# A change to a kernel

A Trainium2 kernel in Tile. Each change is traced through the code before it is run; then its result is given, and at the end why.

## The inputs

From the reference program:

~~~python
D_MODEL = 1024
BATCH = 1
SEQ = 256
DEPTH = 2
N_MIXERS = 2
HEAD_DIM = 64
N_HEADS = D_MODEL // HEAD_DIM
N_RWKV = (DEPTH + 1) // 2
N_MOBA = DEPTH // 2
DECAY_LORA = max(32, int(round(1.8 * D_MODEL ** 0.5 / 32)) * 32)
AAA_LORA = max(32, int(round(1.8 * D_MODEL ** 0.5 / 32)) * 32)
GATE_LORA = max(32, int(round(0.6 * D_MODEL ** 0.8 / 32)) * 32)
GN_EPS = HEAD_DIM * 1e-5
MOBA_BLOCK = 256
MOBA_TOPK = 3
Q_CHUNK = 128
ROPE_THETA = 10000.0
D_FF = -(-8 * D_MODEL // (3 * 256)) * 256
ALPHA = (2 * DEPTH) ** 0.25
BETA = (8 * DEPTH) ** -0.25
LN_EPS = 1e-5
kernel_name = 'rwkv7_moba_deepnorm_hybrid'
_drawn_inputs = setup_inputs
def setup_inputs(seed: int = 0) -> dict:
    key = jax.random.key(seed)
    ks = iter(jax.random.split(key, 32))
    C, H, N, F = D_MODEL, N_HEADS, HEAD_DIM, D_FF
    nrm = lambda shape, s: jax.random.normal(next(ks), shape, jnp.float32) * s
    return {
        'x': nrm((BATCH, SEQ, C), 1.0),
        'rwkv_mu': jax.random.uniform(next(ks), (N_RWKV, 6, C), jnp.float32),
        'rwkv_w_rkv': nrm((N_RWKV, 3, C, C), C ** -0.5),
        'rwkv_w0': jax.random.uniform(next(ks), (N_RWKV, C), jnp.float32, -5.0, 0.5),
        'rwkv_w1': nrm((N_RWKV, C, DECAY_LORA), C ** -0.5),
        'rwkv_w2': nrm((N_RWKV, DECAY_LORA, C), 0.5 * DECAY_LORA ** -0.5),
        'rwkv_a0': nrm((N_RWKV, C), 0.1),
        'rwkv_a1': nrm((N_RWKV, C, AAA_LORA), C ** -0.5),
        'rwkv_a2': nrm((N_RWKV, AAA_LORA, C), 0.5 * AAA_LORA ** -0.5),
        'rwkv_g1': nrm((N_RWKV, C, GATE_LORA), C ** -0.5),
        'rwkv_g2': nrm((N_RWKV, GATE_LORA, C), GATE_LORA ** -0.5),
        'rwkv_k_k': 0.85 + nrm((N_RWKV, C), 0.05),
        'rwkv_k_a': 1.0 + nrm((N_RWKV, C), 0.05),
        'rwkv_r_k': nrm((N_RWKV, H, N), 0.1),
        'rwkv_gn_g': 1.0 + nrm((N_RWKV, C), 0.05),
        'rwkv_gn_b': nrm((N_RWKV, C), 0.02),
        'rwkv_w_o': nrm((N_RWKV, C, C), BETA * C ** -0.5),
        'moba_w_qkv': nrm((N_MOBA, C, 3 * C), C ** -0.5),
        'moba_w_o': nrm((N_MOBA, C, C), BETA * C ** -0.5),
        'ffn_w_in': nrm((DEPTH, C, 2 * F), C ** -0.5),
        'ffn_w_down': nrm((DEPTH, F, C), BETA * F ** -0.5),
        'ln_mix_g': 1.0 + nrm((DEPTH, C), 0.05),
        'ln_mix_b': nrm((DEPTH, C), 0.02),
        'ln_ffn_g': 1.0 + nrm((DEPTH, C), 0.05),
        'ln_ffn_b': nrm((DEPTH, C), 0.02),
    }
def setup_inputs(seed=0):
    import zlib
    import numpy as np
    out = dict(_drawn_inputs(seed))
    spreads = {}
    factors = {'rwkv_w1': 8.0,
     'rwkv_w2': 8.0,
     'rwkv_a0': 6.288,
     'rwkv_k_k': 8.0,
     'rwkv_k_a': 5.326,
     'rwkv_gn_g': 6.049,
     'rwkv_gn_b': 8.0}
    for name, (base, spread) in spreads.items():
        noise = np.random.default_rng([zlib.crc32(name.encode()), seed]).standard_normal(out[name].shape)
        drawn = base * np.exp(spread * noise) if base else spread * noise
        out[name] = __import__('jax').numpy.asarray(drawn.astype(out[name].dtype))
    for name, factor in factors.items():
        out[name] = (out[name] * factor).astype(out[name].dtype)
    return out
~~~

## The kernel

This version passes the check below. Parts that the changes do not touch are left out, as marked.

~~~python
import math
from contextlib import ExitStack
import concourse.bass as bass
import concourse.tile as tile
from concourse import mybir
from concourse._compat import with_exitstack
F32 = mybir.dt.float32
F32R = mybir.dt.float32r
AF = mybir.ActivationFunctionType
ALU = mybir.AluOpType
AX = mybir.AxisListType
PSUM = bass.MemoryType.PSUM
D = 1024
T = 256
H = 16
HD = 64
KT = D // 128
FF = 2816
NJ = FF // 128
C = 64
NC = T // C
# ... lines 22 to 26 left out
HALF = (slice(0, 64), slice(64, 128))
# ... lines 28 to 48 left out
LATE = 0.93
# ... lines 50 to 59 left out
MIXR = 'dve'
# ... lines 61 to 65 left out
LD = {}
# ... lines 67 to 86 left out
class Stream:
# ... lines 88 to 91 left out
        self.wp, self.slot, self.specs, self.I, self.gates = wp, slot, specs, I, gates
        self.nl = self.nu = 0
        self.raw, self.sp, self.freed, self.done, self.ring = {}, {}, {}, {}, []
# ... lines 95 to 159 left out
    def get(self, name):
# ... lines 161 to 165 left out
        self.freed.setdefault(n - 1, self.done[n - 1])
# ... lines 167 to 170 left out
class Clock:
# ... lines 172 to 175 left out
        self.columns = {}
# ... lines 177 to 206 left out
    def charge(self, eng, op, args, kw):
# ... lines 208 to 214 left out
        if op == "dma_start":
            eng, cost, late = "DMA", 1.456 * out.partition_size() * n / 131072, LATE
        elif eng == "PE":
# ... lines 218 to 221 left out
            elif aps[2].dtype == F32R and n >= 256:
# ... lines 223 to 226 left out
        elif eng == "DVE":
            cost, late = 0.068 + n / (1920.0 if op == "tensor_scalar" and not psum else 960.0) * (6 if op == "reciprocal" else 1), 0.128
            cost += 0.0625 * sum(x.free_size() == 1 for x in srcs if n > 1)
        elif eng == "ACT":
            cost, late = (0.05 if psum else 0.094) + n / 1200.0 + 0.094 * (len(aps) - 2), 0.131
            fn = [x for x in args if not hasattr(x, "ap") and x in TABLES]
            if fn and self.table not in TABLES[fn[0]]:
                self.table = TABLES[fn[0]][0]
                self.free[eng] = self.free.get(eng, 0.0) + 1.283
        else:
            cost, late = (0.036 + 0.0009 * n if op == "memset" else 0.15 + 0.0021 * n), 0.155
        if eng == "DMA":
            issue = max(self.queue, self.floor + 0.1)
            self.queue = issue + (0.475 if n >= 1024 or n <= 104 else 0.65)
            start = max(self.free[eng], issue + 1.1)
        else:
            start = max(self.free.get(eng, 0.0), self.floor, self.ready(*srcs))
        if eng == "PE":
# ... lines 245 to 251 left out
        self.free[eng] = start + cost
        for x in [out] + ([kw["accum_out"]] if "accum_out" in kw else []):
            self.write(x, start + cost + late)
class Engine:
    def __init__(self, tc, eng, name, clk):
        self.tc, self.eng, self.name, self.clk, self.last, self.held = tc, eng, name, clk, None, None
    def __getattr__(self, op):
        f = getattr(self.eng, op)
# ... lines 260 to 274 left out
class Issue:
    def __init__(self, clk):
        self.clk, self.now, self.parts, self.n = clk, 0.0, [], 0
    def add(self, rank, gen, thin=False):
        self.parts.append([rank, self.n, 0.0, gen, self.clk.floor, thin])
        self.n += 1
    def reach(self, ev, *aps):
        ev.t = max(self.now, self.clk.ready(*aps))
    def idle(self, eng):
        return lambda: self.clk.free.get(eng, 0.0) - AHEAD
    def after(self, aps, fn, *args, rank=0):
        def part():
            yield aps
            fn(*args)
        self.add(rank, part())
# ... lines 290 to 297 left out
    def run(self):
        while self.parts:
            self.now = max(self.now, self.clk.free.get("PE", 0.0))
            known = [(t, p) for t, p in ((self.when(p[2]), p) for p in self.parts) if t is not None]
            self.now = max(self.now, min(t for t, _ in known))
# ... lines 303 to 310 left out
def weight_specs(a):
    assert FIRST <= LAG <= min(TAIL)
    specs = []
    def s1(name, key, idx, kind="split", cols=128):
        specs.append((name, kind, KT, cols, 128, a[key][idx]))
# ... lines 316 to 328 left out
    for p in range(KT):
# ... lines 330 to 333 left out
        if p == SELAT:
            specs.append(("sel", "cast", KT, 128, 48, a["selT"]))
    for p in range(KT):
# ... lines 337 to 347 left out
    for n, cb in enumerate((0, 2, 4, 1, 3, 5)):
# ... lines 349 to 355 left out
def trunk(ctx, tc, a, out):
    nc = tc.nc
    clk = Clock()
    act, dve, pool = Engine(tc, nc.scalar, "ACT", clk), Engine(tc, nc.vector, "DVE", clk), Engine(tc, nc.gpsimd, "POOL", clk)
    pe, sync = Engine(tc, nc.tensor, "PE", clk), Engine(tc, nc.sync, "SP", clk)
    const = ctx.enter_context(tc.tile_pool(name="const", bufs=1))
    wp = ctx.enter_context(tc.tile_pool(name="wp", bufs=2))
    sm = ctx.enter_context(tc.tile_pool(name="sm", bufs=2))
# ... lines 364 to 371 stand in the diff
        return f"{s}{uid[0]}"
    def bank(name):
        return pp.tile([128, 512], F32, tag="ps", name=nm(name))
    def slot(shape, name, dtype=F32):
# ... lines 376 to 381 stand in the diff
    E = {}
    def ev(name):
        return E.setdefault(name, Event())
    W = Stream((sync, act, dve, pool), wp, slot, weight_specs(a), I, {"wo0": ev(GW), **({"qkv": ev(f"hs0{NJ - 1 - GQ}")} if GQ >= 0 else {})})
    for i in range(2):
        at = [n for n, x in enumerate(W.specs) if x[0] == f"in{i}"][0]
        nxt = [n for n in range(at + 2 * FIRST, len(W.specs)) if W.specs[n][1] == "split"]
        for n in range(2 * FIRST):
            W.hold[nxt[n]] = ev(f"held{i}{n}")
    def mm(ps, lhsT, rhs, start, stop, **kw):
        pe.matmul(ps, lhsT, rhs, start=start, stop=stop, **kw)
    def tr(ps, src):
        pe.transpose(ps, src, ident)
    def table(fn, after):
        t = sm.tile([128, 1], F32, tag="tbl", name=nm("tbl"))
        act.activation(t, after, fn, bias=eps_ln, scale=0.0)
# ... lines 398 to 404 left out
    xT = [slot([4, T + 1], "xT") for _ in range(2)]
    for q in range(2):
        pool.memset(xT[q][:, :, 0:1], 0.0)
    w1a1 = slot([KT, 128], "w1a1")
# ... lines 409 to 419 left out
    ident, mask, scanm = cst[:, 0:128], cst[:, 128:256], cst[:, 256:512]
# ... lines 421 to 423 left out
    dve.tensor_scalar(ommu, vec[:, 0:48], -1.0, 1.0, ALU.mult, ALU.add)
    omka = const.tile([128, 8], F32, name="omka")
    dve.tensor_scalar(omka, vec[:, KA:KA + 8], -1.0, 1.0, ALU.mult, ALU.add)
    selrk = const.tile([128, KT, 2], F32, name="selrk")
    def pieces(new=slot):
        return [(new([4, T], "xhi", F32R), new([4, T], "xlo", F32R)) for _ in range(2)]
    def wide_pieces():
        return [slot([2, 2, T], "xw", F32R) for _ in range(4)]
    def split(hi, lo, src, done=None, eng=dve):
        yield src
        act.copy(out=hi, in_=src)
        yield hi
        eng.tensor_tensor(lo, src, hi.bitcast(F32), ALU.subtract)
        if done is not None:
            done()
    def count(n, fn):
        left = [n]
        def call():
            left[0] -= 1
            if left[0] == 0:
                fn()
        return call
    def c4(x):
        return x.rearrange("p a (c t) -> p a c t", c=NC)
# ... lines 448 to 451 left out
    def mm_s1(ps, w, xs, name=None):
        n = 0
        for k in range(KT):
# ... lines 455 to 457 left out
            for ww, xx in ((w[0], xh), (w[1], xh), (w[0], xl)):
                mm(ps, ww[:, k, :], xx[:, k % 4, :], start=(n == 0), stop=(n == 3 * KT - 1))
# ... lines 460 to 462 left out
    def mm_wide(ps, w, xs):
        for k in range(KT):
            x = xs[k // 2][:, k % 2].rearrange("p a t -> p (a t)")
            mm(ps, w[0][:, k, :], x, start=(k == 0), stop=(k == KT - 1), skip_group_check=True)
            mm(ps[:, :T], w[1][:, k, :], x[:, :T], start=False, stop=(k == KT - 1), skip_group_check=True)
            if k % 4 == 3:
                yield 0.0
    def mm_s2(ps, w, xs, k0, half, first, last):
        n = 0
        for kk in range(2):
            xh, xl = xs[(k0 + kk) // 4]
            k = (k0 + kk) % 4
            for ww, xx in ((w[0], xh), (w[1], xh), (w[0], xl)):
                mm(ps, xx[:, k, TOK[half]], ww[:, kk, :], start=(first and n == 0), stop=(last and n == 5))
# ... lines 477 to 484 left out
    def turn(src, q, name):
        ps = bank(name)
# ... lines 487 to 489 left out
    def layer_norm(hps, x, gb, cuts, done):
        g, b = gb
        st = sm.tile([128, 3, 6], F32, tag="lnst", name=nm("lnst"))
        for n, sl in enumerate(cuts):
            h = hps[n][:, :sl.stop - sl.start]
            yield h
            dve.scalar_tensor_tensor(x[:, sl], x[:, sl], ALPHA, h, ALU.mult, ALU.add)
            dve.bn_stats(st[:, n, :], x[:, sl])
        mv = sm.tile([128, 2], F32, tag="lnmv", name=nm("lnmv"))
        dve.bn_aggr(mv, st[:, :len(cuts), :])
        rs = sm.tile([128, 1], F32, tag="lnrs", name=nm("lnrs"))
        yield mv
        act.activation(rs, mv[:, 1:2], AF.Sqrt, bias=eps_ln, scale=1.0)
        dve.scalar_tensor_tensor(x[:, :512], x[:, :512], mv[:, 0:1], g[:, :512], ALU.subtract, ALU.mult)
        yield rs
        dve.reciprocal(rs, rs)
        for cb in range(2):
            sl = slice(cb * 512, cb * 512 + 512)
            if cb == 1:
                dve.scalar_tensor_tensor(x[:, sl], x[:, sl], mv[:, 0:1], g[:, sl], ALU.subtract, ALU.mult)
            dve.scalar_tensor_tensor(x[:, sl], x[:, sl], rs, b[:, sl], ALU.mult, ALU.add)
            done(cb)
            yield 0.0
    def norm_and_turn(ev_in, hps, x, gb, xs, half, done, cuts):
# ... lines 514 to 519 left out
        fin = count(2 * m, lambda: I.reach(done, *(x[1] for x in parts)))
        def turned(q):
            def part():
                yield x[:, q * 512:(q + 1) * 512]
                v = turn(x, q, "tr")
                for n in range(m):
                    I.add(1, split(*parts[q * m + n], v[:, n * 4 // m:(n + 1) * 4 // m, :], done=fin))
# ... lines 527 to 529 left out
    xx = [slot([4, T], "xx") for _ in range(2)]
# ... lines 531 to 536 left out
    def mix(rank, name, n, new=None, first=False, eng=dve):
        xs = mixed[name] = pieces(new) if new is not None else [slot([4, T], "mix") for _ in range(2)]
        left = count(4, lambda: I.reach(ev(name), *(p for x in xs for p in (x if new is not None else (x,)))))
        def fin(u):
            I.reach(ev(f"{name}{u}"), *(x[:, (u % 2) * 2:(u % 2) * 2 + 2, :] for x in (xs[u // 2] if new is not None else xs[u // 2:u // 2 + 1])))
            left()
        def part(u):
            q, o = u // 2, (u % 2) * 2
            m = half_slot("mx") if new is not None else xs[q][:, o:o + 2, :]
            mus = [vec[:, MU + n * 8 + u * 2 + k:MU + n * 8 + u * 2 + k + 1] for k in range(2)]
            x0, x1, d = xT[q][:, o:o + 2, 0:T], xT[q][:, o:o + 2, 1:T + 1], xx[q][:, o:o + 2, :]
            yield x1
            if first:
                for k in range(2):
                    i = n * 8 + u * 2 + k
                    act.activation(m[:, k, :], x1[:, k, :], AF.Copy, scale=ommu[:, i:i + 1])
                yield m
                for k in range(2):
                    dve.scalar_tensor_tensor(m[:, k, :], x0[:, k, :], mus[k], m[:, k, :], ALU.mult, ALU.add)
            else:
                yield ev("xx")
                if eng is dve:
                    yield I.idle("DVE")
                if eng is pool:
                    i = MU + n * 8 + u * 2
                    pool.tensor_tensor(m, d, vec[:, i:i + 2, None].to_broadcast([128, 2, T]), ALU.mult)
                    pool.tensor_tensor(m, m, x1, ALU.add)
                else:
                    for k in range(2):
                        dve.scalar_tensor_tensor(m[:, k, :], d[:, k, :], mus[k], x1[:, k, :], ALU.mult, ALU.add)
            if first:
                raws[u] = m
                I.reach(ev(f"mx{u}"), m)
            if new is not None:
                yield from split(xs[q][0][:, o:o + 2, :], xs[q][1][:, o:o + 2, :], m, eng=on("x" + name))
            fin(u)
        for u in range(4):
            I.add(rank, part(u))
    av, Ev = [slot([4, T], "a") for _ in range(2)], [slot([4, T], "E") for _ in range(2)]
    G, Gi = [slot([4, NC, C + 1], "G") for _ in range(2)], Ev
    GC = const.tile([128, KT, NC], F32, name="GC")
    def lora():
        ps = bank("lora")[:, :T]
        for k in range(KT):
# ... lines 581 to 583 left out
            mm(ps, w1a1[:, k, :], xT[k // 4][:, k % 4, 1:T + 1], start=(k == 0), stop=False)
        yield ev("xx")
        mw = slot([KT, 128], "mw")
        for o, i in ((0, MU + 8), (64, MU + 32)):
            pool.tensor_tensor(mw[:, :, o:o + 64], w1a1[:, :, o:o + 64],
                               vec[:, i:i + KT, None].to_broadcast([128, KT, 64]), ALU.mult)
        for k in range(KT):
            yield mw[:, k, :]
            yield xx[k // 4][:, k % 4, :]
            mm(ps, mw[:, k, :], xx[k // 4][:, k % 4, :], start=False, stop=(k == KT - 1))
        I.add(1, gate(0, ps))
        I.add(1, gate(1, ps))
    def gate(n, ps):
        hr = sm.tile([128, T], F32R, tag="lr", name=nm("lr"))
        yield ps
        if n == 0:
            src = sm.tile([128, T], F32, tag="lf", name=nm("lf"), bufs=1)
            for h in HALF:
                act.activation(src[h], ps[:64], AF.Tanh)
            yield src
            act.copy(out=hr, in_=src)
        else:
            src = ps
            for h in HALF:
                act.copy(out=hr[h], in_=ps[64:])
        yield hr
        dve.tensor_tensor(hr[64:], src[64:], hr[64:].bitcast(F32), ALU.subtract)
        lst, col, done = ((Ev, W0, "w"), (av, A0, "a"))[n]
        def sigmoid(u, ps):
# ... lines 613 to 616 left out
            if u % 2 == 1:
                I.reach(ev(f"{done}{u // 2}"), lst[u // 2])
# ... lines 619 to 621 left out
        for u in range(4):
            zp = bank("z")
            for j in range(2):
                p = u * 2 + j
                zj, cols = zp[:, j * T:(j + 1) * T], slice(p * 128, (p + 1) * 128)
                mm(zj, hi[:, cols], hr, True, False)
                mm(zj, lo[:, cols], hr, False, True)
            I.after(zp, sigmoid, u, zp)
            yield 0.0
    def decays(g):
# ... lines 632 to 635 left out
        for p in range(4):
            dve.tensor_tensor_scan(Ev[g][:, p, :], scanm, Ev[g][:, p, :], 0.0, ALU.mult, ALU.add)
        yield ev("a1")
        yield Ev[g]
        act.activation(G[g][:, :, :, 1:C + 1], c4(Ev[g]), AF.Exp, scale=-DEC)
# ... lines 641 to 643 left out
        pool.tensor_copy(GC[:, g * 4:g * 4 + 4, :], G[g][:, :, :, C])
    kg, kkr = [slot([4, T], "k") for _ in range(2)], [slot([4, T], "kkr") for _ in range(2)]
    AR = [slot([2, NC, 2, C], "AR") for _ in range(4)]
    nsq, ksrc = [], {}
    def norms(u):
        g, o = u // 2, (u % 2) * 2
        yield ev(f"kk{u}")
        if not nsq:
            nsq.append(bank("ss"))
        sq = half_slot("sq")
        if "sq" in OFF:
            pool.tensor_tensor(sq, kkr[g][:, o:o + 2, :], kkr[g][:, o:o + 2, :], ALU.mult)
# ... lines 656 to 658 left out
        for hf in range(2):
            for j in range(2):
                h = hf * 16 + (u * 2 + j) * 2
                mm(nsq[0][:, h:h + 2], sq[:, j, TOK[hf]], sel2, True, True)
# ... lines 663 to 665 left out
    def rnorms():
# ... lines 667 to 673 left out
        ps = bank("rnT")
# ... lines 675 to 679 left out
        act.copy(out=rnT[:16], in_=ps[:16, :T])
# ... lines 681 to 683 left out
    def weigh(u):
# ... lines 685 to 689 left out
        for j in range(2):
            p = u * 2 + j
            on("ka").tensor_scalar(w[:, j, :], av[g][:, o + j, :], vec[:, KA + p:KA + p + 1], omka[:, p:p + 1],
                              ALU.mult, ALU.add)
        for j, x in enumerate(ksrc[u]):
            js = slice(0, 2) if len(ksrc[u]) == 1 else j
            dve.tensor_tensor(kg[g][:, o:o + 2, :][:, js], x, w[:, js], ALU.mult)
        I.reach(ev(f"ka{u}"), kg[g][:, o:o + 2, :])
        yield ev(f"G{g}")
        yield I.idle("DVE")
        for hp in range(2):
            r = HALF[hp]
            on(f"kb{hp}").tensor_tensor(KB[u][r, :, :, hp, :], c4(kg[g][r, o:o + 2, :]), c4(Gi[g][r, o:o + 2, :]), ALU.mult)
# ... lines 703 to 709 stand in the diff
    rk = {}
    def keys(q):
        g, o = q // 2, (q % 2) * 2
        yield ev("rn")
        rb = bank("rb")
        for j in range(2):
            mm(rb[:, j * T:(j + 1) * T], lora2[2][0][:, q * 2 + j, :], rnT, True, True)
        kk = kkr[g][:, o:o + 2, :]
        yield rb
        dve.tensor_tensor(kk, kk, a2(rb), ALU.mult)
        yield ev(f"G{g}")
        for j in range(2):
            dve.scalar_tensor_tensor(AR[q][:, j, :, 0, :], kkr[g][:, o + j, :].rearrange("p (c t) -> p c t", c=NC),
                                     -1.0, G[g][:, o + j, :, 0:C], ALU.mult, ALU.mult)
        yield ev(f"kd{q}")
        for hp in range(2):
            r = HALF[hp]
            on(f"kk{hp}").tensor_tensor(KB[q][r, :, :, 1 - hp, :], c4(kkr[g][r, o:o + 2, :]), c4(av[g][r, o:o + 2, :]), ALU.mult)
        I.reach(ev(f"kb{q}"), KB[q], AR[q][:, :, :, 0, :])
    def receptance(q, ps):
        g, o = q // 2, (q % 2) * 2
        yield ps
        yield ev(f"G{g}")
        r = a2(ps)
        dve.tensor_tensor(AR[q][:, :, :, 1, :], c4(r), G[g][:, o:o + 2, :, 1:C + 1], ALU.mult)
        I.reach(ev(f"ar{q}"), AR[q][:, :, :, 1, :])
        yield ev(f"ka{q}")
        yield I.idle("DVE")
# ... lines 738 to 767 stand in the diff
            act.copy(out=BKt[q][:, j].rearrange("p a c t -> p c a t"), in_=ps.rearrange("p (c a t) -> p c a t", c=NC, a=2))
        I.add(6, stacked(q))
        for j in range(2):
            ps = bank("bkt")
            for c in range(NC):
                tr(ps[:, c * 128:(c + 1) * 128], KB[q][:, j, c].rearrange("p o t -> p (o t)"))
            I.after(ps, done, j, ps)
            yield 0.0
    AZ = {}
    def stacked(q):
        yield ev(f"sc{q}")
        yield BKt[q]
        yield ev(AZW)
# ... lines 781 to 787 stand in the diff
        I.reach(ev(f"AZ{q}"), AZ[q][:, :, :, 1:])
    def bonus_sums():
        ps = bank("bonus")
        for q in range(4):
            yield ev(f"rk{q}")
            for hf in range(2):
                for j in range(2):
                    p = q * 2 + j
                    mm(ps[:, hf * 16 + p * 2:hf * 16 + p * 2 + 2], rk[q][:, j, TOK[hf]], selrk[:, p, :], True, True)
        yield ps[:, :32]
        act.copy(out=sb, in_=ps[:, :32].rearrange("p (a h) -> p a h", a=2))
        I.reach(ev("sb"), sb)
    def blk(hp, d, d2):
        r = 64 * (1 - hp) + 32 * d
        return SCh[r:r + 32, hp, :, 32 * d2:32 * d2 + 32]
    def inverse():
        LT, TT, TN = slot([32, 32], "LT"), slot([32, 32], "TT"), slot([32, 32], "TN")
        tmp = sm.tile([128, 256], F32, tag="tmp", name="tmp", bufs=1)
# ... lines 806 to 808 left out
        for q in range(4):
            yield ev(f"ld{q}")
        yield I.idle("DVE")
        dve.transpose(LT.rearrange("p s t -> p t s"), LD.rearrange("s h t -> s t h"))
        yield I.idle("DVE")
        for j in range(31):
            n, m = j + 1, 31 - j
            c = 0 if n <= 8 or not SPLITR else 8 if n <= 16 else 16
            for step in range(2):
                for r0, r1 in ((0, c), (c, n)) if c else ((0, n),):
                    t3 = tmp[:, r0 * m:r1 * m].rearrange("p (a b) -> p a b", a=r1 - r0)
                    if step == 0:
                        dve.tensor_tensor(t3, LT[:, j:j + 1, j + 1:].to_broadcast([128, r1 - r0, m]),
                                          TT[:, r0:r1, j:j + 1].to_broadcast([128, r1 - r0, m]), ALU.mult)
# ... lines 823 to 825 left out
        nps, tps = [bank("n1") for _ in range(2)], [bank("t21") for _ in range(2)]
        for hp in range(2):
            I.add(4, merge(hp, TN, nps, tps), True)
        dve.transpose(TN.rearrange("t h s -> t s h"), TT)
        for hp in range(2):
            I.reach(ev(f"TN{hp}"), TN)
        yield I.idle("DVE")
        dve.transpose(LD.rearrange("s h t -> s t h"), TT.rearrange("p s t -> p t s"))
        for hp in range(2):
            I.reach(ev(f"back1{hp}"), LD)
        yield I.idle("DVE")
        for d in (1, 0):
            for hp in range(2):
                r = 64 * (1 - hp) + 32 * d
                dve.tensor_copy(out=blk(hp, d, d), in_=LD[r:r + 32])
                yield I.idle("DVE")
        I.reach(ev("back"), SC)
    ready = count(4, lambda: I.reach(ev("T"), SC))
    def merge(hp, TN, nps, tps):
# ... lines 845 to 848 left out
        for q, hs in parts:
            for i in range(16):
                mm(nps[q][hi, i * 32:(i + 1) * 32], blk(hp, 0, 1)[:, q * 16 + i, :], TN[lo, q * 16 + i, :], True, True)
            I.after(nps[q][hi], lambda q, hs: act.copy(out=TN[hi, hs, :], in_=nps[q][hi].rearrange("p (h s) -> p h s", h=16)), q, hs)
        yield from fill(FILLI[hp])
        yield ev(f"back1{hp}")
        def done(q, hs):
            act.copy(out=blk(hp, 0, 1)[:, hs, :], in_=tps[q][lo].rearrange("p (h s) -> p h s", h=16))
            ready()
        for q, hs in parts:
            yield TN[hi, hs, :]
            for i in range(16):
                mm(tps[q][lo, i * 32:(i + 1) * 32], TN[hi, q * 16 + i, :], LD[hi, q * 16 + i, :], True, True)
            I.after(tps[q][lo], done, q, hs)
        yield from fill(FILLI[2 + hp])
    vt = [slot([D], "v") for _ in range(2)]
    UV = [slot([2, KT, HD], "UV") for _ in range(NC)]
    yt = [slot([H, HD], "y") for _ in range(2)]
    filled = [0]
    def fill(n=1):
        for _ in range(n):
# ... lines 870 to 875 left out
    def recurrence():
        S, zs, sp, fins = [None, None], [None, None], [None, None], {}
        group = [(f, i, f * 4 + i, slice(i * 64, (i + 1) * 64)) for f in range(2) for i in range(4)]
        def each(f):
            for i in range(4):
                for hp in range(2):
                    yield i, f * 4 + i, slice(i * 64, (i + 1) * 64), hp, HALF[hp], HALF[1 - hp]
        def z_done(f, z):
            zs[f] = sm.tile([128, 4, HD], F32, tag="zs", name=nm("zs"))
            act.copy(out=zs[f], in_=z[:, :256].rearrange("p (h d) -> p h d", h=4))
            I.reach(ev(f"zs{f}"), zs[f])
        def step_z(f, c):
            if c > 0:
                yield ev(f"AZ{2 * f + 1}")
                yield UV[c][:, :, f * 4:f * 4 + 4, :]
# ... lines 891 to 897 stand in the diff
            I.after(z[:, :256], z_done, f, z)
        def u_done(f, c, u):
            for hp, cp in ((0, dve.tensor_copy), (1, act.copy)):
                ur = HALF[1 - hp]
                cp(out=UV[c][ur, hp, f * 4:f * 4 + 4, :], in_=u[ur, :256].rearrange("p (h d) -> p h d", h=4))
            I.reach(ev(f"u{f}"), UV[c][:, :, f * 4:f * 4 + 4, :])
        def step_u(f, c):
# ... lines 905 to 911 stand in the diff
            Sn = sm.tile([128, 4, HD], F32, tag=f"S{f}", name=nm("S"))
            sv = s[:, :256].rearrange("p (a d) -> p a d", a=4)
            gc = GC[:, f * 4:f * 4 + 4, c:c + 1].to_broadcast([128, 4, HD])
            if c > 0:
                dve.tensor_tensor(Sn, sv, S[f], ALU.add)
                sv = Sn
            for hp in range(2):
                vr, ur = HALF[hp], HALF[1 - hp]
                dve.tensor_tensor(UV[c + 1][ur, hp, f * 4:f * 4 + 4, :], sv[vr], gc[vr], ALU.mult)
            (dve if c == 0 else pool).tensor_tensor(Sn, sv, gc, ALU.mult)
            S[f] = Sn
            I.reach(ev(f"S{f}"), UV[c + 1][:, :, f * 4:f * 4 + 4, :])
        def step_s(f, c):
            yield ev(f"u{f}")
            s = bank("s")
            for i, p, ds, hp, vr, ur in each(f):
                mm(s[vr, ds], BKt[p // 2][:, p % 2, hp, c, :], UV[c][:, hp, p, :], True, True)
            E[f"S{f}"] = Event()
            I.after(s[:, :256], s_done, f, c, s)
        def y_done(f, c, y):
            y3 = yt[c // 2].rearrange("p (h a) d -> p a h d", a=2)
            for hp in range(2):
                act.copy(out=y3[HALF[c % 2], hp, f * 4:f * 4 + 4], in_=y[HALF[hp], :256].rearrange("p (h d) -> p h d", h=4))
# ... lines 935 to 940 stand in the diff
            if c > 0:
                for i, p, ds, hp, vr, ur in each(f):
# ... lines 943 to 949 stand in the diff
        yield ev("back")
        old = [None, None]
        for c in range(NC):
            for f in range(2):
                g, e = 1 - f, c - 1 + f
                if c > 0:
                    yield ev(f"S{f}")
# ... lines 957 to 960 left out
                if 0 <= e < NC - 1:
# ... lines 962 to 967 left out
        yield from step_y(1, NC - 1, old[1])
        I.reach(ev("rec"))
    gT, Q = [slot([4, T], "gT") for _ in range(2)], [slot([4, T], "Q") for _ in range(2)]
    def bonus():
        yield ev("sb")
        yield ev(BONW)
        for hf in range(2):
# ... lines 975 to 977 left out
            for f in range(2):
                hs = slice(f * 8, f * 8 + 8)
                beng = dict(pool=pool, dve=dve)[BON]
                if BON == "dve":
                    yield I.idle("DVE")
                beng.tensor_tensor(v3[:, hs], v3[:, hs], sb[:, hf, hs, None].to_broadcast([128, 8, HD]), ALU.mult)
            yield ev("g")
            for q in range(2):
# ... lines 986 to 989 left out
                for k in range(4):
                    i = GNB + q * 4 + k
                    dve.scalar_tensor_tensor(Q[q][:, k, TOK[hf]], v[:, k, :], vec[:, i:i + 1], gT[q][:, k, TOK[hf]],
                                             ALU.add, ALU.mult)
                yield Q[q][:, :, TOK[hf]]
                gs, i = gT[q][:, :, TOK[hf]], GNG + q * 4
                pool.tensor_tensor(gs, gs, vec[:, i:i + 4, None].to_broadcast([128, 4, 128]), ALU.mult)
                I.reach(ev(f"Q{hf}{q}"), Q[q][:, :, TOK[hf]], gs)
    xs0 = pieces()
    def group_norm(hf, f):
        st = sm.tile([128, 8, 6], F32, tag="gst", name=nm("gst"))
        mv = sm.tile([128, 8, 2], F32, tag="gmv", name=nm("gmv"))
        rs = sm.tile([128, 8], F32, tag="grs", name=nm("grs"))
# ... lines 1003 to 1011 left out
        act.activation(rs, mv[:, :, 1], AF.Sqrt, bias=eps_gn, scale=1.0)
        dve.tensor_tensor(y, y, mv[:, :, 0:1].to_broadcast([128, 8, HD]), ALU.subtract)
        yield rs
        dve.reciprocal(rs, rs)
        dve.tensor_tensor(y, y, rs[:, :, None].to_broadcast([128, 8, HD]), ALU.mult)
# ... lines 1017 to 1020 left out
        m = sm.tile([128, 4, 128], F32, tag="w2", name=nm("yg"), bufs=6)
        dve.tensor_tensor(m, v, gT[f][:, :, TOK[hf]], ALU.mult)
# ... lines 1023 to 1026 left out
    def k_done(u, ps):
# ... lines 1028 to 1033 left out
        if u < KPS:
            if u > 0:
                act.copy(out=kg[g][:, o:o + 2, :], in_=ps)
            else:
                for j in range(2):
                    act.copy(out=kg[g][:, o + j, :], in_=ps[j])
# ... lines 1040 to 1043 left out
    def v_part(ps, w, hf, q, kks=(0, 1)):
        for kk in kks:
            k = q * 2 + kk
            xh, xl = mixed["xv"][k // 4]
            for n, (ww, xx) in enumerate(((w[0], xh), (w[1], xh), (w[0], xl))):
                mm(ps, xx[:, k % 4, TOK[hf]], ww[:, kk, :], start=(k + n == 0), stop=(k + n == KT + 1))
    def v_done(hf, cb, ps):
        act.copy(out=vt[hf][:, cb * 512:(cb + 1) * 512], in_=ps)
        for c in (2 * hf, 2 * hf + 1):
            for hp in range(2):
                act.copy(out=UV[c][HALF[hp], hp, cb * 4:cb * 4 + 4],
                         in_=ps[HALF[c % 2], :].rearrange("p (h a d) -> p a h d", a=2, d=HD)[:, hp])
        I.reach(ev(f"v{cb}{hf}"), vt[hf][:, cb * 512:(cb + 1) * 512],
                *(x[:, :, cb * 4:cb * 4 + 4] for x in UV[2 * hf:2 * hf + 2]))
    hgs = slot([3, T], "hg", F32R)
    def gates(n, rows, ps):
# ... lines 1060 to 1063 left out
        act.copy(out=hgs[:rows, n * 2, :], in_=x)
        yield hgs[:rows, n * 2, :]
        if n == 0:
            dve.tensor_tensor(hgs[:, 1, :], x, hgs[:, 0, :].bitcast(F32), ALU.subtract)
        else:
            dve.tensor_tensor(hgs[32:64, 2, :], x[32:64], hgs[32:64, 2, :].bitcast(F32), ALU.subtract)
        I.reach(ev(f"hg{n}"), hgs[:rows, n:n * 2 + 1, :] if n else hgs[:, 0:2, :])
    def g_done(u, ps):
        act.copy(out=gT[u // 2][:, (u % 2) * 2:(u % 2) * 2 + 2, :], in_=a2(ps))
# ... lines 1073 to 1079 stand in the diff
            mm(ps, eps_ln.to_broadcast([128, 128]), eps_ln.to_broadcast([128, 512]), True, True)
        for u in range(4):
            if u == 0:
                w = []
                for j in range(2):
                    w.append((yield from W.get("k")))
                ps = [bank("k")[:, :T] for j in range(2)]
                for n in range(4):
                    yield ev(f"mx{n}")
                    for j in range(2):
                        for k in range(2):
                            mm(ps[j], w[j][:, n * 2 + k, :], raws[n][:, k, :], start=(n + k == 0), stop=(n + k == 4))
                        yield 0.0
            else:
                ps = a2(bank("k"))
                for j in range(2):
                    w = yield from W.get("k")
                    yield from mm_s1(ps[:, j, :], w, mixed["xk"], "xk")
            I.after(ps, k_done, u, ps)
            for at, name, ns in ((W2AT, "w2", (0, 1)), (SELAT, "sel", (2,))):
                if u == at // 2:
# ... lines 1101 to 1106 stand in the diff
            for j in range(2):
                w = yield from W.get("r")
                yield from mm_s1(ps[:, j * T:(j + 1) * T], w, mixed["xr"])
# ... lines 1110 to 1121 stand in the diff
        for q in range(4):
            w = yield from W.get("v")
            for hf in range(2):
                v_part(ps[hf], w, hf, q)
                yield 0.0
        for hf in range(2):
            I.after(ps[hf], v_done, hf, 0, ps[hf])
        yield ev("xg")
        for n, rows in enumerate((128, 96)):
            w = yield from W.get("g1")
            ps = bank("g1")
            for k in range(KT):
                mm(ps[:rows, :T], w[:, k, :], mixed["xg"][k // 4][:, k % 4, :], start=(k == 0), stop=(k == KT - 1))
# ... lines 1135 to 1140 left out
        for u in range(4):
            ps = bank("g")
            for j in range(2):
                p = u * 2 + j
                for n, (ww, xx_) in enumerate(((g2[0][0], hgs[:, 0, :]), (g2[0][1], hgs[:, 0, :]), (g2[0][0], hgs[:, 1, :]),
                                               (g2[1][0], hgs[:96, 2, :]))):
                    mm(ps[:, j * T:(j + 1) * T], ww[:, 0, p * 128:(p + 1) * 128], xx_, start=(n == 0), stop=(n == 3))
                yield 0.0
            I.after(ps, g_done, u, ps)
        ws = []
        for _ in range(4):
            ws.append((yield from W.get("v")))
        n = 0
        for hf in range(2):
            ps = bank("v")
# ... lines 1156 to 1164 left out
            I.after(ps, v_done, hf, 1, ps)
        yield ev("xy00")
        xtok = [slot([D], "xtok") for _ in range(2)]
# ... lines 1168 to 1171 left out
        res = [[None] * 2 for _ in range(2)]
        kept = []
        for hf in range(2):
            res[hf] = [bank("o") for _ in range(2)]
# ... lines 1176 to 1188 left out
            if xn is None:
                yield ev("rec")
                l0.close()
                pools["fp"] = ctx.enter_context(tc.tile_pool(name="fp", bufs=2))
# ... lines 1193 to 1196 left out
    def ffn(i, xs, evs, finish):
        hs, acc = {}, [None] * 2
        fp = pools["fp"]
        def total(ps, tag):
            x = fp.tile([128, T], F32, tag=tag, name=nm(tag))
            yield ps
            act.copy(out=x, in_=ps[:, T:])
# ... lines 1204 to 1206 left out
        def hidden(j, ps):
# ... lines 1208 to 1212 left out
            dve.tensor_tensor(sg, sg, u, ALU.mult)
            hh, hl = (fp.tile([128, T], F32R, tag=t, name=nm(t), bufs=max(*TAIL, LAG + 1) + 1) for t in ("hh", "hl"))
# ... lines 1215 to 1221 left out
        def down(j, w, hf, cuts=None):
            hh, hl = hs[j]
            n = 0
            for ww, xx in ((w[0], hh), (w[1], hh), (w[0], hl)):
                for c, sl in enumerate(LAST[i][hf]):
                    if cuts is None or c in cuts:
                        mm(acc[hf][c][:, :sl.stop - sl.start], xx[:, TOK[hf]], ww[:, 0, sl],
# ... lines 1229 to 1231 left out
        first = [slot([FIRST, T], "hf", F32R) for _ in range(2)]
        for j in range(FIRST):
            hs[j] = [x[:, j, :] for x in first]
        def hidden_half(hf, ps):
            v = ps.rearrange("p (j u c) -> p u j c", u=2, c=128)
            yield ps
            sg = sm.tile([128, FIRST, 128], F32, tag="w2", name=nm("sg"), bufs=6)
            act.activation(sg, v[:, 0], AF.Silu)
            yield sg
            dve.tensor_tensor(sg, sg, v[:, 1], ALU.mult)
            yield sg
            t = bank("ht")[:, :FIRST * 128]
# ... lines 1244 to 1251 left out
        for hf in range(2):
            ps = bank("gn")[:, :FIRST * 256]
            for n in range(2 * FIRST):
# ... lines 1255 to 1260 left out
                for k in range(4):
                    x = xs[q * 2 + k // 2][:, k % 2]
                    for ww, xx in ((ws[n][0], x[:, 0]), (ws[n][1], x[:, 0]), (ws[n][0], x[:, 1])):
                        mm(ps[:, j * 256:(j + 1) * 256], xx[:, TOK[hf]], ww[:, k, :],
# ... lines 1265 to 1270 left out
        for j in range(FIRST, NJ):
            ps = [bank("gu") for _ in range(2)]
# ... lines 1273 to 1276 left out
            if j == FIRST:
                for hf in range(2):
                    b = [bank("acc") for _ in range(2)]
# ... lines 1280 to 1286 left out
        for _ in range(TAIL[i]):
# ... lines 1288 to 1295 left out
    def rope(ps, dst, hf, done):
# ... lines 1297 to 1299 left out
        m = fp.tile([128, 2, 8, HD], F32, tag="ro", name=nm("ro"))
        dve.tensor_tensor(m[:, 0], v, att["cos"][:, hf, None, :].to_broadcast([128, 8, HD]), ALU.mult)
        for s in range(2):
            dve.tensor_tensor(m[:, 1, :, s * 32:(s + 1) * 32], v[:, :, (1 - s) * 32:(2 - s) * 32],
                              att["sin"][:, hf, None, s * 32:(s + 1) * 32].to_broadcast([128, 8, 32]), ALU.mult)
# ... lines 1305 to 1309 left out
        act.copy(out=dst[:, :, TOK[hf]], in_=t)
        I.reach(done, dst[:, :, TOK[hf]])
    def pair(p):
# ... lines 1313 to 1318 left out
        ps = [bank("att") for _ in range(2)]
        qT, kT = att["q"][g], att["k"][g]
        for qs, ks in ((slice(0, 128), slice(0, 128)), (slice(128, 256), slice(0, 256))):
            for hp, rs in enumerate(HALF):
                mm(ps[hp][:, qs.start:qs.start + ks.stop], qT[rs, o, qs], kT[rs, o, ks], True, True)
        pts = [None] * 2
        for hp in range(2):
            I.add(2, softmax(2 * p + hp, ps[hp], pts))
        for hp in range(2):
            yield ev(f"pt{2 * p + hp}")
        po, va = bank("pv"), att["v"]
        for n, (cs, ts) in enumerate(((slice(0, 256), slice(0, 256)), (slice(128, 256), slice(256, 384)))):
            for hp, rs in enumerate(HALF):
                hs = slice((2 * p + hp) * 64, (2 * p + hp) * 64 + 64)
                mm(po[rs, cs], va[n][:, hs], pts[hp][:, ts], start=(n == 0), stop=(n == 1), skip_group_check=True)
# ... lines 1334 to 1337 left out
    def softmax(h, ps, pts):
        fp = pools["fp"]
        yield ps[:, :384]
        s = fp.tile([128, 384], F32, tag="sc", name=nm("sc"), bufs=4)
        dve.scalar_tensor_tensor(s, ps[:, :384], SCALE, att["causal"], ALU.mult, ALU.add)
        mx = sm.tile([128, 2], F32, tag="nmx", name=nm("nmx"), bufs=4)
        sums = sm.tile([128, 2], F32, tag="sums", name=nm("sums"), bufs=4)
# ... lines 1345 to 1354 left out
        for i, sl in parts:
            dve.tensor_scalar(s[:, sl], s[:, sl], sums[:, i:i + 1], None, ALU.mult)
        yield s
        tp_ = bank("ptr")
# ... lines 1359 to 1361 left out
        pt = fp.tile([128, 384], F32, tag="pt", name=nm("pt"), bufs=4)
        act.copy(out=pt, in_=tp_[:, :384])
        pts[h % 2] = pt
        I.reach(ev(f"pt{h}"), pt)
    def dense1(xs, xtok):
        fp = pools["fp"]
        cs1 = fp.tile([128, 640], F32, tag="cs1", name="cs1", bufs=1)
# ... lines 1369 to 1373 left out
        att["q"], att["k"] = [slot([4, T], "qT") for _ in range(2)], [slot([4, T], "kT") for _ in range(2)]
        va = att["v"] = [slot([D], "va") for _ in range(2)]
# ... lines 1376 to 1378 left out
        def va_done(cb, ps, hf):
            act.copy(out=va[hf][:, cb * 512:(cb + 1) * 512], in_=ps)
            if hf == 1:
                I.reach(ev(f"va{cb}"), *(x[:, cb * 512:(cb + 1) * 512] for x in va))
        def qkv_done(cb, ps, hf):
            if cb >= 4:
                I.after(ps, va_done, cb - 4, ps, hf)
# ... lines 1386 to 1388 left out
        for n, cb in enumerate((0, 2, 4, 1, 3, 5)):
            ps = [bank("qkv") for _ in range(2)]
            if n == 0:
                ws = []
                for _ in range(4):
# ... lines 1394 to 1409 left out
        res = [[bank("o") for _ in range(2)] for _ in range(2)]
# ... lines 1411 to 1444 left out
                for n in range(OUTS[cb]):
                    c = 512 // OUTS[cb]
                    sl = slice(cb * 512 + n * c, cb * 512 + n * c + c)
                    (sync, act)[n].dma_start(out[0, TOK[hf], sl], xtok[hf][:, sl])
            yield from layer_norm(ps, xtok[hf], gb1, LAST[1][hf], store)
        yield from ffn(1, xs, [ev("x30"), ev("x31")], lambda hf, ps: I.add(1, last(hf, ps)))
    def start():
# ... lines 1452 to 1458 stand in the diff
    I.add(0, start())
    I.add(0, W.run())
    I.add(1, lora())
    for g in range(2):
        I.add(1, decays(g))
    for u in range(4):
        I.add(2, norms(u), True)
        I.add(3, weigh(u))
# ... lines 1467 to 1473 stand in the diff
    I.add(5, recurrence(), True)
    I.add(6, bonus())
    for hf in range(2):
        for f in range(2):
            I.add(7, group_norm(hf, f))
    I.add(30, dense())
    I.run()
# ... lines 1481 to 1483 left out
def _constants():
# ... lines 1485 to 1487 left out
    sel = (np.arange(16)[:, None, None] == 2 * np.arange(KT)[None, :, None] + (pr // 64)[None, None, :]).astype(f)
    s, t = np.arange(64)[:, None], np.arange(64)[None, :]
    m = np.concatenate([(s < t), (s <= t)], axis=1).astype(f)
    mask = np.concatenate([m, m], axis=0)
    scan = np.broadcast_to((np.arange(T) % C != 0).astype(f), (128, T))
    consts = np.concatenate([np.eye(128, dtype=f), mask, scan, sel[:2, 0].T], axis=1)
    inv = (10000.0 ** (-np.arange(0, HD, 2, dtype=np.float64) / HD)).astype(f)
    ang = (np.arange(T, dtype=f)[:, None] * inv[None, :]).astype(f)
# ... lines 1496 to 1501 left out
    sel = np.concatenate([sel, 0 * sel, sel], axis=0).reshape(48, KT * 128)
    return {"consts": consts, "selT": sel, "consts1": consts1}
def _layout(inp):
    import numpy as np
    def s1(w, n=128):
        return w.reshape(KT, 128, w.shape[1] // n, n).transpose(2, 1, 0, 3).reshape(w.shape[1] // n, 128, KT * n)
    def s2(w):
        return w.reshape(4, 2, 128, w.shape[1] // 512, 512).transpose(3, 0, 2, 1, 4).reshape(-1, 128, 1024)
# ... lines 1510 to 1521 left out
    for i in range(2):
        w = inp["ffn_w_in"][i].reshape(KT, 128, 2, NJ, 128).transpose(3, 2, 1, 0, 4)
        d[f"w_in{i}"] = w[FIRST:].reshape(-1, 128, KT * 128)
# ... lines 1525 to 1535 left out
def kernel(**inputs):
# ... lines 1537 to 1540 left out
    for n, v in _arrays(inputs).items():
        arrays[f"in_{n}_dram"] = v
        aps[n] = nc.dram_tensor(f"in_{n}_dram", v.shape, mybir.dt.from_np(v.dtype), kind="ExternalInput").ap()
# ... lines 1544 to 1548 left out
~~~

## The check

Each version is built for the chip and then run in the instruction-level simulator with its race detector on. The run must end, and the outputs must be finite and agree with the reference within bounds. A version can fail by a data race, a semaphore race, a deadlock, NaN or inf, wrong values, a read of memory that it has not written, or a refusal by the build. The simulator fills memory that was never written with NaN and refuses most reads of bytes that still belong to an earlier tile. Tile gives a tile its slot at its first write; tiles of one tag take their slots in the order in which the code first writes them, while other ready work may be reordered; a deadlock over slots is found when the kernel is built.

## Change 1, to the kernel above

~~~diff
--- before.py
+++ after.py
@@ -364,8 +364,9 @@
     tp = ctx.enter_context(tc.tile_pool(name="tp", bufs=NSLOT))
     pp = ctx.enter_context(tc.tile_pool(name="pp", bufs=8, space=PSUM))
     l0 = ctx.enter_context(ExitStack())
-    early = ctx.enter_context(ExitStack())
-    ep = early.enter_context(tc.tile_pool(name="ep", bufs=8))
+    early, early_r = ctx.enter_context(ExitStack()), ctx.enter_context(ExitStack())
+    epr = early_r.enter_context(tc.tile_pool(name="epr", bufs=4, side="right"))
+    ep = early.enter_context(tc.tile_pool(name="ep", bufs=4))
     uid, pools = [0], {}
     def nm(s):
         uid[0] += 1
@@ -376,6 +377,8 @@
         return tp.tile([128] + shape, dtype, tag="t4", name=nm(name))
     def early_slot(shape, name, dtype=F32):
         return ep.tile([128] + shape, dtype, tag="e4", name=nm(name))
+    def early_slot_r(shape, name, dtype=F32):
+        return epr.tile([128] + shape, dtype, tag="er", name=nm(name))
     def half_slot(name, dtype=F32):
         return sm.tile([128, 2, T], dtype, tag="w2", name=nm(name), bufs=6)
     I = Issue(clk)
@@ -703,7 +706,7 @@
         yield I.idle("DVE")
         on("av").tensor_tensor(av[g][:, o:o + 2, :], av[g][:, o:o + 2, :], Gi[g][:, o:o + 2, :], ALU.mult)
         I.reach(ev(f"kd{u}"), KB[u], av[g][:, o:o + 2, :])
-    SC = SCh = LD = None
+    SC = SCh = LD = SR = None
     BKt = [slot([2, 2, NC, C], "BKt") for _ in range(4)]
     KB = [slot([2, NC, 2, C], "KB") for _ in range(4)]
     sb = const.tile([128, 2, 16], F32, name="sb")
@@ -738,30 +741,31 @@
         rk[q] = half_slot("rk")
         dve.tensor_tensor(rk[q], r, kg[g][:, o:o + 2, :], ALU.mult)
         I.reach(ev(f"rk{q}"), rk[q])
-    def scores(q):
+    def scores(q, n):
         yield ev(f"kb{q}")
-        yield ev(f"ar{q}")
-        yield ev("SC")
-        fin = count(4, lambda: I.reach(ev(f"sc{q}"), SC[:, :, q * 2:q * 2 + 2]))
-        left = count(4, lambda: I.reach(ev(f"ld{q}"), LD))
-        def done(j, hp, ps):
-            for d in range(2):
-                r, h = 64 * (1 - hp) + 32 * d, (q * 2 + j) * NC
-                act.copy(out=LD[r:r + 32, h:h + NC, :],
-                         in_=ps[r:r + 32].rearrange("p (c t) -> p c t", c=NC)[:, :, 32 * d:32 * d + 32])
-            left()
-            dve.tensor_tensor(SC[:, hp, q * 2 + j], ps.rearrange("p (c t) -> p c t", c=NC),
-                              mask[:, None, :].to_broadcast([128, NC, 128]), ALU.mult)
+        if n == 1:
+            yield ev(f"ar{q}")
+        yield ev(("SC", "SR")[n])
+        dst = (SC, SR)[n]
+        fin = count(2, lambda: I.reach(ev(f"{('sc', 'sr')[n]}{q}"), dst[:, :, q * 2:q * 2 + 2]))
+        left = count(2, lambda: I.reach(ev(f"ld{q}"), LD))
+        def done(j, ps):
+            if n == 0:
+                for hp in range(2):
+                    for d in range(2):
+                        r, h = 64 * (1 - hp) + 32 * d, (q * 2 + j) * NC
+                        act.copy(out=LD[r:r + 32, h:h + NC, :], in_=ps[r:r + 32, hp, :, 32 * d:32 * d + 32])
+                left()
+            dve.tensor_tensor(dst[:, :, q * 2 + j], ps,
+                              mask[:, None, None, n * C:n * C + C].to_broadcast([128, 2, NC, C]), ALU.mult)
             fin()
         for j in range(2):
-            for hp in range(2):
-                rs = HALF[hp]
-                ps = bank("sc")
-                for c in range(NC):
-                    mm(ps[:, c * 128:(c + 1) * 128], KB[q][rs, j, c].rearrange("p o t -> p (o t)"),
-                       AR[q][rs, j, c].rearrange("p o t -> p (o t)"), True, True)
-                I.after(ps, done, j, hp, ps)
-                yield 0.0
+            ps = bank("sc").rearrange("p (a c t) -> p a c t", a=2, c=NC)
+            for c in range(NC):
+                for hp, rs in enumerate(HALF):
+                    mm(ps[:, hp, c, :], KB[q][rs, j, c].rearrange("p o t -> p (o t)"), AR[q][rs, j, c, n, :], True, True)
+            I.after(ps, done, j, ps)
+            yield 0.0
     def transposed(q):
         yield ev(f"sc{q}")
         def done(j, ps):
@@ -781,7 +785,7 @@
         AZ[q] = slot([2, 2, NC, C], "AZ")
         for hp in range(2):
             vr, ur = HALF[hp], HALF[1 - hp]
-            act.copy(out=AZ[q][vr, :, hp, 1:], in_=SC[vr, hp, q * 2:q * 2 + 2, 1:, 0:64])
+            act.copy(out=AZ[q][vr, :, hp, 1:], in_=SC[vr, hp, q * 2:q * 2 + 2, 1:, :])
             yield AZ[q][vr, :, hp, 1:]
             pool.tensor_copy(out=AZ[q][ur, :, hp, 1:], in_=AR[q][vr, :, 1:, 0, :])
             yield AZ[q][ur, :, hp, 1:]
@@ -891,7 +895,7 @@
             z = bank("z")
             for i, p, ds, hp, vr, ur in each(f):
                 if c == 0:
-                    mm(z[ur, ds], SC[vr, hp, p, c, 0:64], UV[c][vr, hp, p, :], True, True)
+                    mm(z[ur, ds], SC[vr, hp, p, c, :], UV[c][vr, hp, p, :], True, True)
                 else:
                     mm(z[ur, ds], AZ[p // 2][:, p % 2, hp, c, :], UV[c][:, hp, p, :], True, True)
             E[f"zs{f}"] = Event()
@@ -905,7 +909,7 @@
             yield ev(f"zs{f}")
             u = bank("u")
             for i, p, ds, hp, vr, ur in each(f):
-                mm(u[ur, ds], SC[ur, hp, p, c, 0:64], zs[f][ur, i, :], True, True)
+                mm(u[ur, ds], SC[ur, hp, p, c, :], zs[f][ur, i, :], True, True)
             E[f"u{f}"] = Event()
             I.after(u[:, :256], u_done, f, c, u)
         def s_done(f, c, s):
@@ -935,6 +939,8 @@
             fins[f, c // 2]()
         def step_y(f, c, Sc):
             yield ev(f"u{f}")
+            for q in (2 * f, 2 * f + 1):
+                yield ev(f"sr{q}")
             if c % 2 == 0:
                 fins[f, c // 2] = count(2, lambda: I.reach(ev(f"y{c // 2}{f}"), yt[c // 2]))
             y = bank("y")
@@ -943,7 +949,7 @@
                     mm(y[vr, ds], AR[p // 2][vr, p % 2, c, 1, :], Sc[vr, i, :], start=(i == 0), stop=False,
                        skip_group_check=True)
             for i, p, ds, hp, vr, ur in each(f):
-                mm(y[vr, ds], SC[:, hp, p, c, 64:128], UV[c][:, hp, p, :], start=(c == 0), stop=True,
+                mm(y[vr, ds], SR[:, hp, p, c, :], UV[c][:, hp, p, :], start=(c == 0), stop=True,
                    skip_group_check=True)
             I.after(y[:, :256], y_done, f, c, y, rank=1)
         yield ev("T")
@@ -1073,7 +1079,7 @@
         if u == 3:
             I.reach(ev("g"), *gT)
     def dense0():
-        nonlocal SC, SCh, LD
+        nonlocal SC, SCh, LD, SR
         yield eps_ln
         ps = bank("warm")
         for _ in range(DUMMY):
@@ -1101,6 +1107,12 @@
                     for n in ns:
                         lora2[n] = yield from W.get(name)
                         I.reach(ev(f"w2{n}"))
+        early.close()
+        scp = l0.enter_context(tc.tile_pool(name="scp", bufs=1))
+        SC = scp.tile([128, 2, KT, NC, C], F32, name="SC")
+        SCh = SC.rearrange("p a h c t -> p a (h c) t")
+        LD = scp.tile([128, 32, 32], F32, name="LD")
+        I.reach(ev("SC"))
         yield ev("xr")
         for q in range(4):
             ps = bank("r")
@@ -1110,12 +1122,10 @@
             I.add(3, receptance(q, ps))
             if q == 2:
                 mix(3, "xv", 3, slot, eng=dict(pool=pool, dve=dve)[MIXV])
-        early.close()
-        scp = l0.enter_context(tc.tile_pool(name="scp", bufs=1))
-        SC = scp.tile([128, 2, KT, NC, 128], F32, name="SC")
-        SCh = SC.rearrange("p a h c t -> p a (h c) t")
-        LD = scp.tile([128, 32, 32], F32, name="LD")
-        I.reach(ev("SC"))
+        early_r.close()
+        srp = l0.enter_context(tc.tile_pool(name="srp", bufs=1, side="right"))
+        SR = srp.tile([128, 2, KT, NC, C], F32, name="SR")
+        I.reach(ev("SR"))
         yield ev("xv")
         mix(3, "xg", 5, eng=dict(pool=pool, dve=dve)[MIXG])
         ps = [bank("v") for _ in range(2)]
@@ -1452,7 +1462,7 @@
         mix(0, "xk", 2, early_slot, True)
         yield from shifts()
         I.reach(ev("xx"), *xx)
-        mix(2, "xr", 0, early_slot, eng=dict(pool=pool, dve=dve)[MIXR])
+        mix(2, "xr", 0, early_slot_r, eng=dict(pool=pool, dve=dve)[MIXR])
         yield ev("xr")
         for p in range(KT):
             pool.tensor_scalar(selrk[:, p, :], sel2, vec[:, RK + p:RK + p + 1], None, ALU.mult)
@@ -1467,7 +1477,8 @@
     I.add(2, rnorms())
     for q in range(4):
         I.add(2, keys(q), True)
-        I.add(4, scores(q))
+        I.add(3, scores(q, 0))
+        I.add(5, scores(q, 1))
         I.add(5, transposed(q))
     I.add(4, inverse(), True)
     I.add(6, bonus_sums(), True)
~~~

### Trace

1. The hunks, in order.
- Pools: `ep` goes from 8 to 4 slots (tag `e4`); new pool `epr`, 4 slots, `side="right"`, under `early_r`.
- `early_slot_r` hands out tag `er` from `epr`.
- `SR` is declared.
- `scores(q, n)`: one `bank("sc")` per j, viewed `[128, 2, NC, 64]`; both `hp` write it; n=0 fills `LD` and `SC`, n=1 fills `SR`; events `sc{q}`, `sr{q}`, `ld{q}`.
- `stacked`, `step_z`, `step_u`: `SC[..., 0:64]` becomes `SC[..., :]`.
- `step_y` waits for `sr{2f}`, `sr{2f+1}` and reads `SR` in place of `SC[..., 64:128]`.
- `dense0`: `early.close()`, `scp`, `SC` (last dim 64) and `LD` move before the r projections; `early_r.close()`, `srp` and `SR` take the old place.
- `mix "xr"` uses `early_slot_r`.
- `scores(q, 0)` is added at rank 3 and `scores(q, 1)` at rank 5.

2. Do four slots suffice for each early pool? `pieces(new)` makes 2 x (hi, lo) = 4 tiles of `[128, 4, 256]` x 4 bytes = 4096 bytes a partition. `mix(0, "xk", 2, early_slot, True)` takes 4 of tag `e4`, and `mix(2, "xr", 0, early_slot_r, ...)` takes 4 of tag `er`. The old 8 was these two sets together. Each tile has its own slot, so no tile waits for another to be released.

3. Is `ep` closed before its last reader? The readers of `mixed["xk"]` are `mm_s1(ps[:, j, :], w, mixed["xk"], "xk")` for u = 1..3, inside the loop that ends just above the new `early.close()`. `mm_s1` yields on the xk events in lines left out. For u = 0 the matmuls read `raws[n]`, which are `half_slot("mx")` tiles of pool `sm`. `mixed["xr"]` is last read in the `for q in range(4)` loop of r, and `early_r.close()` follows that loop. Both closes stand after their last printed use.

4. Space and pool order. Before: `ep` 32 KiB, replaced by `SC` 2·8·4·128·4 = 32768 bytes plus `LD` 4096, 36 KiB. After: `scp` holds 16384 + 4096 while `epr` holds 16384, 36 KiB; then `srp` at 16384 replaces `epr`, 36 KiB again. The peak is unchanged but starts earlier. Left side: `ep` closes, `scp` opens. Right side: `epr` closes, `srp` opens. `l0.close()` unwinds `srp`, then `scp`. The Trainium skill does not say what `side="right"` requires, so nothing is built on it.

5. The new matmul loop, run for q = 0, j = 0. The bank is 512 fp32 columns, viewed as a·256 + c·64 + t.
- c = 0, hp = 0: `lhsT = KB[0][0:64, 0, 0]` as `[64, 128]`, `rhs = AR[0][0:64, 0, 0, n, :]` as `[64, 64]`, output on 128 partitions, columns 0..63.
- c = 0, hp = 1: operands on partitions 64..127, output on 128 partitions, columns 256..319.
- c = 1: columns 64..127, then 320..383.
- c = 3: columns 192..255, then 448..511.
The shapes agree (K = 64, M = 128, N = 64) and the eight outputs cover the bank once.

6. Do the written-bits harm the values? Every matmul has `True, True`. The Trainium skill, "PSUM — Partial Sum Buffer", states that a first matmul clears the bits of the bank, not the data, and overwrites its own columns. Nothing accumulates here, so earlier columns keep their results.

7. Do the two `hp` matmuls collide in the bank? The Trainium skill, "TensorE: Matmul & The Clock Gate", states that the row position of a tile comes from the start partition of `lhsT` and `rhs`, and that matmuls in distinct row groups run concurrently. With `rs = HALF[0]` the row tile starts at 0; with `rs = HALF[1]` it starts at 64. In `for hp, rs in enumerate(HALF): mm(ps[:, hp, c, :], ...)` these two are issued back to back, with no yield and no instruction of another engine between them. Both write all 128 partitions, so all four quadrants, of the one tile from `bank("sc")`. The PSUM page cited in step 6 also states that different row tiles cannot access one bank at the same time, that software must synchronize them, and that disjoint columns of a bank and quadrant still collide. The columns differ (0..63 against 256..319), and the pair, two TensorE instructions, has queue order only. Start and end in program order do not keep them from overlapping in time. The removed code took `ps = bank("sc")` inside `for hp`, one bank for each row tile; that separation is gone. This is a bank conflict, eight alternating writes per bank, in 16 banks (4 q x 2 j x 2 n).

8. Do the passing loops over `hp` contradict this? `step_u`: operands on `ur`, output `u[ur, ds]`. `step_z` at c = 0: operands on `vr`, output `z[ur, ds]`. The first loop of `step_y`: operands on `vr`, output `y[vr, ds]`. In each, the two row tiles write opposite partition halves, so different quadrants of the bank. `pair` gives each `hp` its own `bank("att")`. The new loop is the only printed place where two row tiles of one tiling mode write the same bank and the same quadrants.

9. `done` for n = 0. Old column c·128 + o·64 + t with `32 * d:32 * d + 32` lay in o = 0. New `ps[r:r + 32, hp, :, 32 * d:32 * d + 32]` reads the same values: r = 64, 96 for hp = 0 and r = 0, 32 for hp = 1, h = 0 for the first pair and 28 for q = 3, j = 1. `left` and `fin` are each called once per j, matching `count(2, ...)`. The ScalarE and VectorE reads of one bank tile are different engines, which Tile serializes, as in the old `done`.

10. The mask. `mask[:, None, None, n * C:n * C + C]` is `(s < t)` for n = 0 and `(s <= t)` for n = 1, as in `_constants`. Broadcast to `[128, 2, 4, 64]` it has three free dims, and `dst[:, :, q * 2 + j]` is `[128, 2, NC, C]`. One input is in PSUM, one in SBUF, which VectorE allows.

11. Who writes `SC` and `SR` before they are read? `SC` is written whole over q, j by n = 0. `blk` uses columns up to 32·1 + 32 = 64, inside the new width. `dst = (SC, SR)[n]` is evaluated after `yield ev(("SC", "SR")[n])`, so it is not `None`. `step_y(f, ...)` reads p = 4f..4f+3, that is q = 2f and 2f+1, exactly the events it now waits for.

12. Removed waits. `sc{q}` no longer implies `ar{q}`. n = 0 reads only `AR[..., 0, :]`, covered by `kb{q}`; `stacked` reads the same half; `transposed` reads `KB`. `step_y` reads `AR[..., 1, :]` after `sr{q}`, which follows `ar{q}`. Slot lifetimes of `KB` in `tp` lengthen until `scores(q, 1)`; `NSLOT` is left out, so no count can be formed.

13. Weighing. Values, coverage, counts and pool closes hold. The fault of step 7 lies in the instruction stream itself and appears at the first `scores(0, 0)` bank on every schedule. A refusal over space or `side`, or a slot deadlock, would come earlier but has no printed line behind it. The forecast is a PSUM bank conflict between the two row-tile matmuls, reported as a data race.

Verdict before the run: it fails with a data race (chance of passing: 14 in 100).

### Result

The version failed with a data race.

~~~text
PsumBankConflict: PSUM bank conflict (core 0): PE WRITE(sc121_827) and the earlier PE WRITE(sc121_827) both use PSUM bank 7, partitions 0-31, and nothing orders them: the earlier instruction is PE instruction #343 and engine PE is only synchronized with PE instructions through #314. PSUM collision: two Tensor Engine matmuls from different row tiles (stationary operands at SBUF partitions 0 and 64, tiling mode 64x128) write the same PSUM bank quadrant (partitions 0-127 and 0-127) without ordering. The PE array runs different row tiles of one tiling mode concurrently; on trn2 this is NRT error 1004 (PSUM_COLLISION) at 4 or more fp32 columns per matmul and silently wrong sums at 1-2 columns.
Prior Instruction I-828 :  PE Matmult wait:S[DVE_49]>=73 out=[dt.float32@sc121_827_set:[[512, 128], [1, 64]]] in=[dt.float32@AR19_123_set:[[1024, 64], [1, 64]], dt.float32@KB27_133_set:[[1024, 64], [1, 128]]] start_tensor_calc=True stop_tensor_calc=True tile_size=(64, 128) tile_position=(0, 0) 
Current Instruction I-829 :  PE Matmult wait:S[Pool_49]>=35 out=[dt.float32@sc121_827_set+256:[[512, 128], [1, 64]]] in=[dt.float32@AR19_123_set+65536:[[1024, 64], [1, 64]], dt.float32@KB27_133_set+65536:[[1024, 64], [1, 128]]] start_tensor_calc=True stop_tensor_calc=True tile_size=(64, 128) tile_position=(64, 0) 
~~~

## Trying a fix

Step 7 found this fault. PE instructions I-828 and I-829 are the c = 0 pair of `mm(ps[:, hp, c, :], ...)`: row tiles 0 and 64, both writing `sc121_827` in PSUM bank 7, at columns 0 and 256. A repair must keep each row tile in its own bank; gathering both `j` under one `hp` does so.

~~~diff
--- before.py
+++ after.py
@@ -750,20 +750,20 @@
         fin = count(2, lambda: I.reach(ev(f"{('sc', 'sr')[n]}{q}"), dst[:, :, q * 2:q * 2 + 2]))
         left = count(2, lambda: I.reach(ev(f"ld{q}"), LD))
-        def done(j, ps):
+        def done(hp, ps):
             if n == 0:
-                for hp in range(2):
-                    for d in range(2):
-                        r, h = 64 * (1 - hp) + 32 * d, (q * 2 + j) * NC
-                        act.copy(out=LD[r:r + 32, h:h + NC, :], in_=ps[r:r + 32, hp, :, 32 * d:32 * d + 32])
+                for d in range(2):
+                    r, h = 64 * (1 - hp) + 32 * d, q * 2 * NC
+                    act.copy(out=LD[r:r + 32, h:h + 2 * NC, :].rearrange("p (a c) t -> p a c t", a=2),
+                             in_=ps[r:r + 32, :, :, 32 * d:32 * d + 32])
                 left()
-            dve.tensor_tensor(dst[:, :, q * 2 + j], ps,
+            dve.tensor_tensor(dst[:, hp, q * 2:q * 2 + 2], ps,
                               mask[:, None, None, n * C:n * C + C].to_broadcast([128, 2, NC, C]), ALU.mult)
             fin()
-        for j in range(2):
+        for hp, rs in enumerate(HALF):
             ps = bank("sc").rearrange("p (a c t) -> p a c t", a=2, c=NC)
-            for c in range(NC):
-                for hp, rs in enumerate(HALF):
-                    mm(ps[:, hp, c, :], KB[q][rs, j, c].rearrange("p o t -> p (o t)"), AR[q][rs, j, c, n, :], True, True)
-            I.after(ps, done, j, ps)
+            for j in range(2):
+                for c in range(NC):
+                    mm(ps[:, j, c, :], KB[q][rs, j, c].rearrange("p o t -> p (o t)"), AR[q][rs, j, c, n, :], True, True)
+            I.after(ps, done, hp, ps)
             yield 0.0
     def transposed(q):
~~~

Each `sc` bank now receives eight matmuls from one row tile, in queue order, and the two `hp` tiles are separate. The bank stays full with 2·4·64 = 512 columns, the total stays at 16 banks, and both counts stay at two. `LD` receives eight heads for each `hp`, at the same positions as before. The remaining risk is a fault hidden behind the first one, such as a slot deadlock over `KB` or a hazard at `SR`, which the left-out scheduler lines make hard to exclude. Chance of passing: 82 in 100.

The patched version passed the check.

The pass confirms that one row tile per bank removes the conflict and that no other fault shows in the simulator; the patched version was not run on a chip. The patch cures the fault without adding a wait. It keeps the split into `SC` and `SR` and gives up only the alternation of row tiles within `for c in range(NC)`. The printed code shows no further place to mend. A bank for each row tile is one repair, not the only one: outputs in different quadrants, or a synchronization between the two row tiles, would also satisfy the rule. The eight entries of `LD` for each `hp` and `q` are two heads (`j`) times `NC` = 4 chunks, not eight heads.

## Why change 1 failed

The deciding rule stands in the Trainium skill, "PSUM — Partial Sum Buffer": different row tiles may not access one bank at the same time, and software must order them. Before the change, `ps = bank("sc")` inside `for hp` gave each row tile its own bank. A chip would be harmed (not run): at 64 fp32 columns per matmul, the page gives error 1004.

The trace in hindsight. Step 7 decided it and holds. The remark of step 12 that the lifetimes of `KB` lengthen is not shown: the old `scores(q)` already read `KB` after `ar{q}` and after an event at the place where `SR` now stands, and `transposed(q)` reads it after `sc{q}` in both versions. Step 3 rested on left-out yields in `mm_s1`; steps 4 and 12 left `side="right"`, space and `NSLOT` open. The failing version built and ran, so neither a refusal nor a slot deadlock came first, and the patched version passed with the same pools.

The `AR` operand of I-828 has no offset and that of I-829 has `+65536`, exactly 64 rows of 1024, so j = 0, c = 0 and n = 0. The message names `AR19` and `KB27`, the first tiles of `AR` and `KB`, so q = 0 and the `scores(0, 0)` of step 13 is confirmed.

To carry over. When a change packs the outputs of several matmuls into one PSUM tile, compare the start partitions of their operands: if they differ (separate row tiles of one tiling mode) and the outputs share a quadrant of the bank, disjoint columns and queue order do not protect them.
